# A change to a kernel

A Trainium2 kernel in raw Bass. Each change is traced through the code before it is run; then its result is given, and at the end why.

## The inputs

From the reference program:

~~~python
D_MODEL = 1024
BATCH = 1
SEQ = 1024
DEPTH = 1
HEAD_DIM = 64
BLK = 128
CONV_CH = D_MODEL // 4
CONV_K = 31
SWA_HEADS = 4
SWA_KV_HEADS = 2
SWA_WINDOW = 128
RET_HEADS = 4
RET_QK = 64
RET_V = 128
NSA_HEADS = 4
NSA_CMP_LEN = 32
NSA_CMP_STRIDE = 16
NSA_CMP_HIDDEN = 256
NSA_SLC_LEN = 64
NSA_TOPN = 8
NSA_WINDOW = 512
NSA_FORCE = 1e4
N_EXPERTS = 64
TOP_K = 6
N_GROUPS = 8
TOPK_GROUPS = 4
D_EXPERT = D_MODEL // 4
ROUTE_SCALE = 2.5
MOE_BLK = 128
N_BRANCH = 4
ALPHA = (2 * DEPTH) ** 0.25
BETA = (8 * DEPTH) ** -0.25
LN_EPS = 1e-5
NEG_INF = -1e30
IN_WIDTHS = (
    2 * CONV_CH,
    SWA_HEADS * HEAD_DIM, SWA_KV_HEADS * HEAD_DIM, SWA_KV_HEADS * HEAD_DIM,
    RET_HEADS * RET_QK, RET_HEADS * RET_QK, RET_HEADS * RET_V, RET_HEADS * RET_V,
    NSA_HEADS * HEAD_DIM,
    HEAD_DIM, HEAD_DIM, HEAD_DIM, HEAD_DIM, HEAD_DIM, HEAD_DIM,
    3 * NSA_HEADS,
    N_BRANCH * D_MODEL,
)
kernel_name = 'hybrid_conv_swa_retention_nsa_moe_deepnorm'
~~~

The reference program's inputs, by name, type and shape:

~~~text
x: float32 [1, 1024, 1024]
w_in: float32 [1, 1024, 7308]
conv_dw: float32 [1, 31, 256]
conv_db: float32 [1, 256]
conv_ln_g: float32 [1, 256]
conv_ln_b: float32 [1, 256]
swa_sink: float32 [1, 4]
ret_gn_g: float32 [1, 512]
ret_gn_b: float32 [1, 512]
nsa_pe_k: float32 [1, 32, 64]
nsa_w1_k: float32 [1, 2048, 256]
nsa_w2_k: float32 [1, 256, 64]
nsa_pe_v: float32 [1, 32, 64]
nsa_w1_v: float32 [1, 2048, 256]
nsa_w2_v: float32 [1, 256, 64]
p_conv: float32 [1, 256, 1024]
p_swa: float32 [1, 256, 1024]
p_ret: float32 [1, 512, 1024]
p_nsa: float32 [1, 256, 1024]
w_out: float32 [1, 1024, 1024]
ln1_g: float32 [1, 1024]
ln1_b: float32 [1, 1024]
router_w: float32 [1, 64, 1024]
router_b: float32 [1, 64]
moe_wg: float32 [1, 64, 1024, 256]
moe_wu: float32 [1, 64, 1024, 256]
moe_wd: float32 [1, 64, 256, 1024]
sh_wg: float32 [1, 1024, 256]
sh_wu: float32 [1, 1024, 256]
sh_wd: float32 [1, 256, 1024]
ln2_g: float32 [1, 1024]
ln2_b: float32 [1, 1024]
~~~

## The kernel

This version passes the check below. Parts that the changes do not touch are left out, as marked.

~~~python
from contextlib import ExitStack
# ... lines 2 to 8 stand in the diff
S = 1024
KD = D // P
NT = S // P
HALF = 512
CONV_K, CONV_C = 31, 2
DH = 64
NCMP, CMP_LEN, CMP_STRIDE, CMP_HID = 63, 32, 16, 256
NSLC, SLC = 16, 64
E, NG, TOPG, TOPK, FE = 64, 8, 4, 6, 256
# ... lines 18 to 20 left out
ROUTE = 2.5
# ... lines 22 to 25 left out
MAXB = 128
# ... lines 27 to 33 left out
def constants():
# ... lines 35 to 65 left out
    return {k: np.ascontiguousarray(v, dtype=np.float32) for k, v in out.items()}
def constants_moe():
    r = np.arange(P)[:, None]
    out = {}
# ... lines 70 to 80 stand in the diff
    return {k: np.ascontiguousarray(v, dtype=np.float32) for k, v in out.items()}
def packed(tables):
    at, offs = 0, {}
# ... lines 84 to 242 left out
def bcast(ap, axis, n):
    ap = ap.unsqueeze(axis)
    shape = list(ap.shape)
    shape[axis] = n
    return ap.broadcast_to(shape)
class Order:
    def __init__(self, eng, sem):
        self.eng, self.sem, self.n = eng, sem, 0
# ... lines 251 to 254 left out
def front(nc, d, c_ap, c_at, yt, gates, y_done, half_merged, wo_in, piece_in, sem, keep):
    with ExitStack() as ctx:
        work_at = (nc.sbuf_base + 31) // 32 * 32
        def sb(name, shape, dt=F32):
            return ctx.enter_context(nc.sbuf_tensor(name, shape, dt))
        cst = sb('a_const', [P, c_ap.shape[1]])
        def const(name):
            at, width = c_at[name]
            return cst[:, at:at + width]
# ... lines 264 to 289 left out
        bank = [ctx.enter_context(nc.psum_tensor(f'a_bank{i}', [P, HALF], F32)) for i in range(8)]
# ... lines 291 to 346 left out
        W = work_at
        work = [nc.alloc_sbuf_tensor_at(f'work{i}', [P, KD * S], F32, offset=W + 4 * KD * S * i)[:, :] for i in range(2)]
        merged, w_out = (w.rearrange('p (k s) -> p k s', k=KD) for w in work)
# ... lines 350 to 531 left out
        def _(pe):
            def quarter(q):
                c, h, part = q // 4, q // 2 % 2, q % 2
# ... lines 535 to 556 left out
            for item in SCHEDULE:
# ... lines 558 to 589 left out
                elif what == 'ret_a':
# ... lines 591 to 605 left out
                    for e in range(2):
                        rows = slice(64 * e, 64 * e + 64)
# ... lines 608 to 660 left out
                elif what == 'hidden':
# ... lines 662 to 664 left out
                    for l in range(item[1], item[1] + HID_STEP):
                        for kv in range(2):
                            rows = slice(64 * kv, 64 * kv + 64)
# ... lines 668 to 683 left out
                elif what == 'cmp_score':
# ... lines 685 to 688 left out
                    for h in range(4):
                        rows = slice(64 * (h % 2), 64 * (h % 2) + 64)
# ... lines 691 to 694 left out
                elif what == 'score':
# ... lines 696 to 706 left out
                    L = pr['nb'] * P
                    for at in range(0, L, HALF):
                        w = min(HALF, L - at)
                        for e in range(2):
                            rows = slice(64 * e, 64 * e + 64)
# ... lines 712 to 714 left out
                elif what == 'pv':
# ... lines 716 to 722 left out
                    first = blocks[0] == 0 and kind != 'sel'
# ... lines 724 to 756 left out
        def _(act):
# ... lines 758 to 786 left out
            for item in SCHEDULE:
# ... lines 788 to 868 left out
                elif what == 'exp':
                    u = item[1]
                    (pr, h), s = unit(u), u % SLOTS
                    L = pr['nb'] * P
# ... lines 873 to 915 left out
        def _(dve):
# ... lines 917 to 920 left out
            for item in SCHEDULE:
# ... lines 922 to 995 left out
                elif what == 'ret_b':
# ... lines 997 to 1003 left out
                    else:
                        for e in range(2):
                            rows = slice(64 * e, 64 * e + 64)
# ... lines 1007 to 1046 left out
                elif what == 'max':
                    u = item[1]
                    (pr, h), s = unit(u), u % SLOTS
                    kind, n, L = pr['kind'], pr['n'], pr['nb'] * P
                    if u == 0:
                        order.after(dve.tensor_scalar(sink8[:, :], sink8[:, :], 8.0, None, ALU.mult))
                    table = {'swa': const('dist_swa'), 'win': const('dist_win'), 'sel': dist_n[:, 0:L]}[kind]
                    table = table[:, table.shape[1] - L:]
# ... lines 1055 to 1070 left out
                elif what == 'norm':
                    u = item[1]
                    (pr, h), s = unit(u), u % SLOTS
                    kind, n, L = pr['kind'], pr['n'], pr['nb'] * P
# ... lines 1075 to 1088 left out
                elif what == 'fill' and item[2] == 'pe':
                    dve.wait_ge(fill_out, item[1] + 1)
                    src = kcvc.rearrange('p (i l) -> p l i', l=CMP_STRIDE)
                    for part in range(2):
                        rows = slice(CMP_STRIDE * part, CMP_STRIDE * (part + 1))
# ... lines 1094 to 1144 left out
            for j in range(KD):
                for h in range(2):
# ... lines 1147 to 1157 left out
                                order.after(ins)
                    ins.then_inc(half_merged, 1)
        return work
# ... lines 1161 to 1167 stand in the diff
        x1_n = x1[:, 0:NT * D].rearrange('p (n d) -> p n d', d=D)
        x1_t = x1[:, NT * D + NU * D:2 * NT * D].rearrange('p (t k c) -> p t k c', t=NU, c=P)
        spare = x1[:, 2 * NT * D:2 * NT * D + 2048]
        scores = sb('scores', [P, NT, E])
# ... lines 1172 to 1177 left out
        bank = [ctx.enter_context(nc.psum_tensor(f'e_bank{i}', [P, HALF], F32)) for i in range(8)]
        s_gu = sh[:, 0:4096].rearrange('p (k f) -> p k f', k=KD)
        s_d = sh[:, 4096:6144].rearrange('p (k n) -> p k n', k=2)
        def const(name):
            at, width = c_at[name]
            return cst[:, at:at + width]
# ... lines 1184 to 1187 left out
        hidden, silu, u_sb = (norm1[:, 512 * i:512 * (i + 1)].rearrange('p (s f) -> p s f', s=2) for i in range(3))
        hid_t = [a.rearrange('p (j c) -> p j c', j=2) for a in (norm1[:, 1536:1792], work[:, 2048:2304])]
        n_blk, end_blk, le, ek = (norm1[:, 1792 + 64 * i:1792 + 64 * (i + 1)] for i in range(4))
# ... lines 1191 to 1204 left out
        u_hi = nc.alloc_sbuf_tensor_at('u_hi', [P, 2, 2, 2, FE], F32R, offset=work_at + 4 * 6 * D)
        x_hi = nc.alloc_sbuf_tensor_at('x_g_hi', [P, 2, KD, P], F32R, offset=work_at + 4 * 2 * D)
        x_lo = nc.alloc_sbuf_tensor_at('x_g_lo', [P, 4, P], F32R, offset=sh_at + 16 * D + 16 * P)
        u_lo = [nc.alloc_sbuf_tensor_at(f'u_lo{j}', [P, 2, 2, FE], F32R, offset=at) for j, at in enumerate(
# ... lines 1209 to 1230 stand in the diff
        e_in, s_gu_done = sem('early_in'), sem('s_gu_done')
        x_in = acc_row_in = piece_in
        ln_in, id_in = sem('ln_in'), sem('id_in')
# ... lines 1234 to 1238 left out
        d_hi_ready, d_lo_ready, h_hi_ready = sem('d_hi_ready'), sem('d_lo_ready'), sem('h_hi_ready')
        zero_set, zero_in = sem('zero_set'), sem('zero_in')
        scattered = [sem('scattered0'), sem('scattered1')]
# ... lines 1242 to 1250 stand in the diff
        x_scaled, acc_rest, last_done = sem('x_scaled'), sem('acc_rest'), sem('last_done')
# ... lines 1252 to 1264 stand in the diff
        def trips(eng):
            eng.wait_ge(tab_ready, 1)
            return eng.value_load(table[0:1, 2 * MAXB:2 * MAXB + 1], min_val=1, max_val=MAXB // 2 - 4)
# ... lines 1268 to 1274 stand in the diff
            return u.rearrange('p m k f -> p m (k f)')
        @block.sync
        def _(sp):
# ... lines 1278 to 1286 left out
            def up_landed(s, turn):
                sp.wait_ge(w_gu_in[s], 32 * turn + 32)
                sp.sem_inc(gu_landed, 1)
# ... lines 1290 to 1307 left out
            sp.dma_start(g1, d['ln1_g'].broadcast_to([P, D])).then_inc(ln_in, 16)
            sp.dma_start(b1, d['ln1_b'].broadcast_to([P, D])).then_inc(ln_in, 16)
            sp.dma_start(cst[:, :], consts_moe).then_inc(e_in, 16)
            sp.dma_start(rb[:, :], d['router_b'].broadcast_to([P, E])).then_inc(e_in, 16)
# ... lines 1312 to 1321 left out
            for t in range(NT):
                if t == NT - 1:
                    sp.wait_ge(mix_done, NT)
                    load_up(0, 0)
# ... lines 1326 to 1331 stand in the diff
            up_landed(0, 0)
            up_landed(1, 0)
# ... lines 1334 to 1347 left out
            for k in range(E - 4, E):
                step(k, k % 4, k // 4)
                if k == E - 3:
                    sp.wait_ge(gu_blocks, blocks_until(E - 4) + 2)
# ... lines 1352 to 1361 left out
            for t in range(NT):
                sp.dma_start(rows2[:, t, :], acc[t * P:(t + 1) * P, :]).then_inc(acc_row_in[t], 16)
            for t in range(NT - 1):
                sp.wait_ge(row_done, t + 1)
                sp.dma_start(out[0, t * P:(t + 1) * P, :], rows2[:, t, :]).then_inc(out_stored, 16)
            for h in range(2):
                cols = slice(h * HALF, (h + 1) * HALF)
                sp.wait_ge(last_done, h + 1)
                sp.dma_start(out[0, S - P:S, cols], rows2[:, NT - 1, cols]).then_inc(out_stored, 16)
            sp.wait_ge(out_stored, 16 * (NT + 1))
        @block.gpsimd
        def _(pool):
            def gather(s, blk):
                pool.wait_ge(idx_ready, blk + 1)
                if not isinstance(blk, int) or blk >= 2:
                    pool.wait_ge(xt_done, blk)
                pool.sem_inc(gathers, 1)
                pool.indirect_dma_start(out=x_g[:, s, :], out_offset=None, in_=x1d[:, :],
                                        in_offset=bass.IndirectOffsetOnAxis(ap=idx[:, s:s + 1], axis=0),
                                        bounds_check=S - 1, oob_is_err=False).then_inc(gathered[s], 16)
            def shared_hidden(t):
                s = t % 2
                pool.wait_ge(s_silu, t + 1)
                if t >= 2:
# ... lines 1386 to 1404 stand in the diff
                        gather(k, k)
                pool.wait_ge(s_y, t + 1)
                pool.tensor_tensor(s_acc[:, s, :], s_acc[:, s, :], s_row[:, s, :], ALU.add).then_inc(s_acc_ready, 1)
                pool.wait_ge(s_acc_ready, t + 1)
                pool.dma_start(acc[t * P:(t + 1) * P, :], s_acc[:, s, :]).then_inc(acc_in[s], 16)
# ... lines 1410 to 1414 left out
            def body(b, s, i, ahead=True):
# ... lines 1416 to 1418 left out
                pool.wait_ge(so_ready, b + 2)
                pool.wait_ge(scattered[s], 16 * i + 16)
                pool.sem_inc(gathers, 1)
                pool.indirect_dma_start(out=(acc, acc_odd)[s][:, :], out_offset=bass.IndirectOffsetOnAxis(ap=idx_out[:, s:s + 1], axis=0),
# ... lines 1423 to 1429 stand in the diff
            for s in range(2):
                body(2 * n + s, s, n, ahead=False)
# ... lines 1432 to 1436 left out
            for t in range(NT):
                pool.wait_ge(acc_row_in[t], 48)
                pool.dma_start(out=rows2[:, t, :], in_=acc_odd[t * P:(t + 1) * P, :], accum_op=ALU.add).then_inc(odd_in[t], 16)
            pool.wait_ge(ln_in2, 32)
            for t in range(NT - 1):
                pool.wait_ge(gained, t + 1)
                pool.tensor_tensor(rows2[:, t, :], rows2[:, t, :], b2, ALU.add).then_inc(row_done, 1)
        @block.tensor
        def _(pe):
# ... lines 1446 to 1455 left out
            def shared_up(t, part=None):
                s = t % 2
                if t >= 2 and part != 1:
                    pe.wait_ge(s_silu, t - 1)
                for k in range(KD) if part is None else range(4 * part, 4 * part + 4):
                    ins = pe.matmul(bank[s][:, :], turned_x1(t)[:, k, :], (s_gu if t < NU else tail_gu)[:, k, :], start=k == 0,
                                    stop=k == KD - 1)
                if part != 0:
                    ins.then_inc(s_gu_done, 1)
# ... lines 1465 to 1488 left out
            def up(blk, s, e, part):
                if part == 0:
                    pe.wait_ge(gu_landed, e + 1)
                    pe.wait_ge(xgt_ready, blk + 1)
                    pe.wait_ge(h_ready, blk + 1)
                split = part == 1 and not (isinstance(blk, int) and blk == 0)
                if split:
                    pe.wait_ge(u_lo_dve, 3 * blk)
                out = bank[s][:, :].rearrange('p (m f) -> p m f', m=2)
                for k in range(4 * part, 4 * part + 4):
                    if split:
                        j, i = divmod(k - 4, 2)
                        hi, lo = x_hi[:, s, k, :], x_lo[:, k - 4, :]
                        pe.matmul(out, hi, u_hi[:, j, :, i, :], start=False, stop=False)
                        pe.matmul(out, hi, u_lo[j][:, :, i, :], start=False, stop=False)
                        ins = pe.matmul(out, lo, u_hi[:, j, :, i, :], start=False, stop=k == KD - 1)
                    else:
                        ins = pe.matmul(out, x_gt[:, s, k, :],
                                        w_gu[:, bass.ds(e & 3, 1), :, k, :].rearrange('p a m f -> p (a m) f'),
                                        start=k == 0, stop=k == KD - 1)
                if part == 1:
                    ins.then_inc(gu_blocks, 1)
            def down(b, s):
                pe.wait_ge(d_lo_ready, 2 * b + 2)
                pe.wait_ge(ht_ready, b + 2)
                pe.wait_ge(y_act, b + 1)
                for h in range(2):
                    cols = slice(h * HALF, (h + 1) * HALF)
                    for j in range(2):
                        for i, (x, w) in enumerate(((h_hi, d_hi), (h_hi, d_lo), (h_lo, d_hi))):
# ... lines 1519 to 1534 stand in the diff
                ins = pe.matmul(o, const('before'), mask[:, n, :], start=True, stop=n == 0)
                if n:
# ... lines 1537 to 1543 stand in the diff
                if t:
                    pe.wait_ge(scored, t)
                for k in range(KD):
                    ins = pe.matmul(bank[6][:, t * E:(t + 1) * E], turned_x1(t)[:, k, :], r_t[:, k, :],
# ... lines 1548 to 1557 left out
            def blocks():
                pe.wait_ge(ek_done, 1)
                for i in range(2):
                    pe.matmul(bank[5][0:1, i * MAXB:(i + 1) * MAXB], ek[:, i:i + 1], ident, start=True, stop=True)
                pe.matmul(bank[5][0:1, 2 * MAXB:2 * MAXB + 1], ek[:, 2:3], const('ones')[:, 0:1], start=True,
                          stop=True).then_inc(tab_done, 1)
# ... lines 1564 to 1578 left out
            pe.wait_ge(half_merged, 2 * KD)
            pe.wait_ge(wo_in, 64)
# ... lines 1581 to 1593 left out
            pe.wait_ge(pre_read, NT - 1)
            shared_up(0)
            router(NT - 2)
            counts(NT - 4)
            turn_x1(NT - 1)
            counts(NT - 3)
            shared_up(1, 0)
            router(NT - 1)
            shared_up(1, 1)
            shared_turn(0)
            shared_up(2, 0)
            counts(NT - 2)
            counts(NT - 1)
            shared_up(2, 1)
            shared_down(0)
            blocks()
# ... lines 1610 to 1618 stand in the diff
            shared_down(2)
            shared_turn(3)
# ... lines 1621 to 1634 stand in the diff
                    ins = pe.transpose(bank[6][:, j * P:(j + 1) * P],
                                       hidden[:, s, :].rearrange('p (c k) -> p k c', k=2)[:, j, :], ident)
                ins.then_inc(ht_done, 1)
                if not ahead1:
                    pe.wait_ge(tail_in, 48)
# ... lines 1640 to 1648 stand in the diff
                down(b, s)
            turn(1, 1, 16)
            pe.wait_ge(words_ready, 1)
# ... lines 1652 to 1669 left out
        def _(act):
# ... lines 1671 to 1677 left out
            def up_high(slot, j):
                act.activation(up_part(u_hi[:, j, :, :, :]), up_weights(slot, j), ACT.Copy).then_inc(u_hi_ready, 1)
# ... lines 1680 to 1743 left out
            def tail_gated(t):
                act.wait_ge(s_gu_done, t + 1)
                act.activation(silu[:, t % 2, :], bank[t % 2][:, 0:FE], ACT.Silu).then_inc(s_silu, 1)
# ... lines 1747 to 1756 left out
            def body(b, s, i, ahead1=True, ahead=True):
                w = word_of(act, b)
                down_high(b, w & 63)
                act.wait_ge(ht_done, b + 3)
                act.activation(h_hi, bank[6][:, 0:2 * P].rearrange('p (j c) -> p j c', j=2), ACT.Copy
                               ).then_inc(h_hi_ready, 1)
                if ahead1:
                    gated(b + 1, 1 - s)
# ... lines 1765 to 1774 stand in the diff
                act.activation(y_out[:, s, HALF:D], bank[3][:, :], ACT.Copy).then_inc(y_act, 1)
            act.wait_ge(words_ready, 1)
# ... lines 1777 to 1782 left out
            def deviation(t):
                act.wait_ge(mv_done2, t + 1)
                act.activation(sd[:, t % 2:t % 2 + 1], mv[:, t % 2, 1:2], ACT.Sqrt, bias=eps[:, 0:1]).then_inc(sd_done2, 1)
# ... lines 1786 to 1812 left out
        def _(dve):
# ... lines 1814 to 1818 left out
            def normed1(t):
                s, row = t % 2, x1_n[:, t, :]
# ... lines 1821 to 1835 left out
                dve.tensor_tensor(row, row, b1, ALU.add).then_inc(x1_done, 1)
            def chosen(n):
# ... lines 1838 to 1852 left out
                X(dve.match_replace(cut, top, cand, -3e38))
                X(dve.tensor_scalar(mask[:, n, :], cut[:, 0:E], -3e38, None, ALU.is_equal))
                if n:
                    dve.tensor_tensor(run[:, n, :], run[:, n - 1, :], mask[:, n, :], ALU.add).then_inc(mask_done, 1)
# ... lines 1857 to 1888 stand in the diff
            X(dve.reduce_sum(n_blk[:, :], c8, AX.X))
            X(dve.memset(end_blk[:, :], 1.0))
            X(dve.tensor_tensor_scan(le[:, :], end_blk[:, :], n_blk[:, :], 0.0, ALU.mult, ALU.add))
            dve.tensor_copy(ends[:, :], le[0:1, :])
            X(dve.tensor_scalar(end_blk[:, :], le[:, :], const('row'), None, ALU.is_le))
            X(dve.reduce_sum(ek[:, 0:1], end_blk[:, :], AX.X))
            X(dve.tensor_tensor(end_blk[:, :], end_blk[:, :], n_blk[:, :], ALU.mult))
            X(dve.reduce_sum(ek[:, 1:2], end_blk[:, :], AX.X))
# ... lines 1897 to 1947 stand in the diff
                dve.tensor_tensor(up_part(u_lo[0]), up_weights(slot, 0), up_part(u_hi[:, 0, :, :, :]).bitcast(F32),
                                  ALU.subtract).then_inc(u_lo_dve, 1)
                dve.wait_ge(u_hi_ready, 2 * blk)
                dve.tensor_tensor(up_part(u_lo[1]), up_weights(slot, 1), up_part(u_hi[:, 1, :, :, :]).bitcast(F32),
                                  ALU.subtract).then_inc(u_lo_dve, 1)
            def row_low(blk, s):
                dve.wait_ge(xgt_ready, blk + 1)
                dve.tensor_tensor(x_lo[:, :, :], bank[5][:, :].rearrange('p (k c) -> p k c', k=4),
                                  x_hi[:, s, 4:8, :].bitcast(F32), ALU.subtract).then_inc(u_lo_dve, 1)
            def down_low(b, slot):
                for j in range(2):
                    dve.wait_ge(d_hi_ready, 2 * b + j + 1)
                    dve.tensor_tensor(d_lo[:, j, :], w_d[:, bass.ds(slot, 1), j, :].rearrange('p a f -> p (a f)'),
                                      d_hi[:, j, :].bitcast(F32), ALU.subtract).then_inc(d_lo_ready, 1)
                dve.wait_ge(h_hi_ready, b + 1)
                dve.tensor_tensor(h_lo, bank[6][:, 0:2 * P].rearrange('p (j c) -> p j c', j=2), h_hi.bitcast(F32),
# ... lines 1964 to 2001 stand in the diff
            def tail_hidden(t):
                dve.wait_ge(s_silu, t + 1)
                dve.tensor_tensor(hidden[:, t % 2, :], bank[t % 2][:, FE:2 * FE], silu[:, t % 2, :], ALU.mult
# ... lines 2005 to 2007 left out
            dve.wait_ge(ht_done, 2 * n + 3)
            tail_hidden(4)
            dve.wait_ge(ht_done, 2 * n + 4)
# ... lines 2011 to 2013 left out
            dve.wait_ge(ln_in2, 32)
            def scales(t):
                s = t % 2
                dve.wait_ge(sd_done2, t + 1)
# ... lines 2018 to 2023 left out
            for t in range(NT):
# ... lines 2025 to 2039 left out
                dve.bn_aggr(mv[:, s, :], stats[:, s, :, :]).then_inc(mv_done2, 1)
# ... lines 2041 to 2047 left out
            for h in range(2):
                cols = slice(h * HALF, (h + 1) * HALF)
                X(dve.tensor_tensor(rows2[:, NT - 1, cols], rows2[:, NT - 1, cols], g2[:, cols], ALU.mult))
                dve.tensor_tensor(rows2[:, NT - 1, cols], rows2[:, NT - 1, cols], b2[:, cols], ALU.add).then_inc(last_done, 1)
def program(nc, d, consts, c_at, consts_moe, e_at, out):
    yt = nc.dram_tensor('yt', (10, P, S), F32, kind='Internal').ap()
# ... lines 2054 to 2059 stand in the diff
        d = dict(d, ident=consts_moe[:, e_at['ident'][0]:e_at['ident'][0] + P])
        used = []
        def sem_mixers(name):
            used.append(nc.alloc_semaphore(name=name))
            return used[-1]
        y_done, half_merged, wo_in, piece_in = sem('y_done'), sem('half_merged'), sem('wo_in'), [sem(f'piece_in{i}') for i in range(8)]
        work = front(nc, d, consts, c_at, yt, gates, y_done, half_merged, wo_in, piece_in, sem_mixers, sem)
        for i in range(2):
            rings_at = (nc.sbuf_base + 31) // 32 * 32
            ctx.enter_context(nc.sbuf_tensor(f'held{i}', [P, KD * S], F32))
        merged, w_out = (w.rearrange('p (k s) -> p k s', k=KD) for w in work)
        assert nc.sbuf_base == rings_at + 4 * KD * S
# ... lines 2072 to 2078 stand in the diff
    nc = bacc.Bacc('TRN2', target_bir_lowering=False, num_devices=1)
    (c_tab, c_at), (e_tab, e_at) = packed(constants()), packed(constants_moe())
    arrays = {f'in_{k}': np.ascontiguousarray(inputs[k]) for k in IN_NAMES}
# ... lines 2082 to 2087 left out
~~~

## The check

Each version is built for the chip and then run in the instruction-level simulator with its race detector on. The run must end, and the outputs must be finite and agree with the reference within bounds. A version can fail by a data race, a semaphore race, a deadlock, NaN or inf, wrong values, a read of memory that it has not written, or a refusal by the build. The simulator fills memory that was never written with NaN and refuses most reads of bytes that still belong to an earlier tile. The race detector takes semaphore waits and drains, with what follows from them, as order. Queue order serves between TensorE's matmuls and transposes, except in the row-tile case below; on another engine it does not order a compute instruction's write after an earlier compute instruction's read, whatever the distance. It also counts as data races, when nothing orders them, two engines on one PSUM bank and 32-partition quadrant, reads included; two matmuls from different row tiles of one tiling mode into one bank and quadrant; and two Pool instructions in which different Q7 cores both read or both write the same 16 partitions, the cores being counted from each operand's start partition. A wait on an engine's compute instruction covers its earlier compute instructions. Most reads of SBUF or PSUM bytes last written under another tensor's name are refused, padding included.

## Change 1, to the kernel above

~~~diff
--- before.py
+++ after.py
@@ -2,7 +2,7 @@
 import numpy as np
 import concourse.bass as bass
 from concourse import mybir
-F32, F32R, I32, BF16 = mybir.dt.float32, mybir.dt.float32r, mybir.dt.int32, mybir.dt.bfloat16
+F32, F32R, I32 = mybir.dt.float32, mybir.dt.float32r, mybir.dt.int32
 ALU, ACT, AX = mybir.AluOpType, mybir.ActivationFunctionType, mybir.AxisListType
 P = 128
 D = 1024
@@ -70,11 +70,9 @@
     out['ident'] = np.eye(P)
     out['before'] = (r < np.arange(P)[None, :])
     out['ones'] = np.ones((P, P))
-    out['rank'] = np.tile(np.arange((NT + 1) * P)[None, :], (P, 1))
-    out['tile_tok'] = np.tile(P * np.arange(NT)[None, :] - 1024.0, (P, 1))
+    out['token'] = P * np.arange(NT)[None, :] + r
     out['row'] = r
-    out['neg_row'] = -1.0 * r
-    out['row_dummy'] = r + 1024.0
+    out['expert1'] = np.tile(np.arange(E)[None, :] + 1.0, (P, 1))
     out['even'] = (r % 2 == 0) & (r > 0)
     out['steps'] = np.tile(np.where(np.arange(8) > 0, P * np.arange(8), -1)[None, :], (P, 1))
     out['lower'] = np.tile((np.arange(8)[None, :] < np.arange(8)[:, None]).reshape(1, -1), (P, 1))
@@ -1161,7 +1159,7 @@
 CMP_FILL = next(item[1] for item in SCHEDULE if item[0] == 'fill' and item[2] == 'cmp')
 EARLY_LOADS = 16 * 5
 SPLIT = [(0, 2), (2, 4), (4, 8), (8, 10)]
-def back(nc, d, c_at, merged, w_out, work, rings_at, half_merged, wo_in, piece_in, consts_moe, x1d, acc, acc_odd, x1, out, sem):
+def back(nc, d, c_at, merged, w_out, work, rings_at, half_merged, wo_in, piece_in, consts_moe, x1d, acc, acc_odd, slots, x1, out, sem):
     with ExitStack() as ctx:
         def sb(name, shape, dt=F32):
             return ctx.enter_context(nc.sbuf_tensor(name, shape, dt))
@@ -1209,22 +1207,21 @@
             (sh_at + 20 * D, spare_at))]
         x_gt = work[:, 2048:4096].rearrange('p (s k c) -> p s k c', s=2, c=P)
         g2, b2 = (w_gu[:, 1, 1, 4 * i:4 * i + 4, :].rearrange('p k f -> p (k f)') for i in range(2))
-        zero_at = (nc.sbuf_base + 31) // 32 * 32
-        one_hot = sb('one_hot', [P, 2, NT, P], BF16)
-        assert nc.sbuf_base == zero_at + 4 * D
-        zero = nc.alloc_sbuf_tensor_at('zero', [P, D], F32, offset=zero_at)[:, :]
-        mask, run, pos = (spare[:, 512 * i:512 * (i + 1)].rearrange('p (n e) -> p n e', n=NT) for i in range(3))
+        zero = sb('zero', [P, D])[:, :]
+        slots_sb = sb('slots_sb', [P, (NT + 1) * E, 2], I32)
+        mask, run = (spare[:, 512 * i:512 * (i + 1)].rearrange('p (n e) -> p n e', n=NT) for i in range(2))
+        picked = spare[:, 1024:1024 + TOPK * E].rearrange('p (i e) -> p i e', i=TOPK)
         small = lambda at, width: spare[:, 1536 + at:1536 + at + width]
-        biased, t8, cand, cut, gate_w = small(0, E), small(64, E), small(128, E + 2), small(194, E + 2), small(260, E)
+        biased, t8, cand, cut, key = small(0, E), small(64, E), small(128, E + 2), small(194, E + 2), small(260, E)
         gs, cut_g, top_g, top, g_sum = small(324, 12), small(336, 12), small(348, 8), small(356, 8), small(364, 1)
+        key_top, gate6 = small(366, 8), small(374, TOPK)
         steps = work[:, 0:512].rearrange('p (e s) -> p e s', s=8)
-        info = sb('info', [P, NT, E, 6], BF16)
+        entry, place = sb('entry', [P, NT, TOPK, 2], I32), sb('place', [P, NT, TOPK], I32)
         table, ends = sb('table', [1, 2 * MAXB + 1], I32), sb('ends', [1, E], I32)
-        words = sb('words', [1, MAXB - 4], I32)
-        table_f, words_f = work[0:1, 3072:3072 + 2 * MAXB], work[0:1, 3072 + 2 * MAXB:3072 + 3 * MAXB - 4]
-        found, idx_f = sb('found', [P, 2, 6]), sb('idx_f', [P, 1])
-        row_gate = sb('row_gate', [P, 4])
-        idx_kept, idx, idx_out = sb('idx_kept', [P, 2], I32), sb('idx', [P, 2], I32), sb('idx_out', [P, 2], I32)
+        words = sb('words', [1, MAXB - 2], I32)
+        table_f = work[0:1, 3072:3072 + 2 * MAXB]
+        row_gate = sb('row_gate', [P, 2])
+        idx, idx_out = sb('idx', [P, 2], I32), sb('idx_out', [P, 2], I32)
         rows2 = x1[:, NT * D:2 * NT * D].rearrange('p (n d) -> p n d', d=D)
         tail_t = u_sb.rearrange('p s (j c) -> p s j c', j=2)
         scale, shift = sb('ln2_scale', [P, NT]), sb('ln2_shift', [P, NT])
@@ -1242,9 +1239,9 @@
         odd_in = [sem(f'odd_in{t}') for t in range(NT)]
         words_ready, u_hi_ready, u_lo_pool, u_lo_dve = (sem('words_ready'), sem('u_hi_ready'), sem('u_lo_pool'),
                                                         sem('u_lo_dve'))
-        d_order, mask_done, pos_done, ek_done, tab_done, tab_ready, route_ready = (
-            sem('d_order'), sem('mask_done'), sem('pos_done'), sem('ek_done'), sem('tab_done'), sem('tab_ready'),
-            sem('route_ready'))
+        d_order, mask_done, counted, ek_done, tab_done, tab_ready, placed, slots_put, slots_in, slots_set = (
+            sem('d_order'), sem('mask_done'), sem('counted'), sem('ek_done'), sem('tab_done'), sem('tab_ready'),
+            sem('placed'), sem('slots_put'), sem('slots_in'), sem('slots_set'))
         s_silu, s_h, s_ht, s_ht_out, s_down, s_y, s_acc_ready = (
             sem(n) for n in ('s_silu', 's_h', 's_ht', 's_ht_out', 's_down', 's_y', 's_acc_ready'))
         acc_in = [sem('acc_in0'), sem('acc_in1')]
@@ -1252,13 +1249,13 @@
         w_gu_in, w_d_in = ([sem(f'{n}{i}') for i in range(4)] for n in ('w_gu_in', 'w_d_in'))
         gathered = [sem('gathered0'), sem('gathered1')]
         gu_landed, d_landed, gu_blocks, d_blocks = sem('gu_landed'), sem('d_landed'), sem('gu_blocks'), sem('d_blocks')
-        oh_ready, idx_done, idx_ready, xt_done, xgt_ready, sg_ready, h_ready, ht_done, ht_ready, \
+        idx_ready, gate_ready, xt_done, xgt_ready, sg_ready, h_ready, ht_done, ht_ready, \
             y_act, gathers, so_ready = (
-                sem(n) for n in ('oh_ready', 'idx_done', 'idx_ready', 'xt_done', 'xgt_ready', 'sg_ready',
+                sem(n) for n in ('idx_ready', 'gate_ready', 'xt_done', 'xgt_ready', 'sg_ready',
                                  'h_ready', 'ht_done', 'ht_ready', 'y_act', 'gathers', 'so_ready'))
         scale_done, normed, gained = sem('scale_done'), sem('normed'), sem('gained')
-        ln_in2, mv_done2, sd_done2, row_done, out_stored, f_order = (
-            sem(n) for n in ('ln_in2', 'mv_done2', 'sd_done2', 'row_done', 'out_stored', 'f_order'))
+        ln_in2, mv_done2, sd_done2, row_done, out_stored = (
+            sem(n) for n in ('ln_in2', 'mv_done2', 'sd_done2', 'row_done', 'out_stored'))
         block = ctx.enter_context(nc.Block())
         CREDIT = ((gu_blocks, 2), (d_blocks, 2), (h_ready, 2), (ht_done, 2), (y_act, 1), (xt_done, 1),
                   (ht_ready, 1), (so_ready, 1))
@@ -1268,7 +1265,7 @@
         def expert_of(eng, b):
             return eng.value_load(table[0:1, bass.ds(b, 1)], min_val=0, max_val=E - 1)
         def word_of(eng, c):
-            return eng.value_load(words[0:1, bass.ds(c, 1)], min_val=0, max_val=9 * 2 ** 18 - 1)
+            return eng.value_load(words[0:1, bass.ds(c, 1)], min_val=0, max_val=2 ** 20 - 1)
         def up_weights(slot, j):
             return w_gu[:, bass.ds(slot, 1), :, 4 + 2 * j:6 + 2 * j, :].rearrange('p a m k f -> p (a m) (k f)')
         def up_part(u):
@@ -1326,6 +1323,9 @@
                 sp.wait_ge(x1_done, t + 1)
                 sp.dma_start(x1d[t * P:(t + 1) * P, :], x1_n[:, t, :]).then_inc(x1_stored, 16)
             load_up(1, 1)
+            sp.wait_ge(slots_put, 16 * NT * TOPK)
+            sp.dma_start(slots_sb[:, 0:NT * E, :].rearrange('p (j e) w -> p j (e w)', e=E),
+                         slots.rearrange('(j p e) w -> p j (e w)', j=NT, e=E)).then_inc(slots_in, 16)
             for t in range(NU, NT):
                 sp.wait_ge(x_scaled, t - NU + 1)
                 sp.dma_start(acc[t * P:(t + 1) * P, :], x1_n[:, t, :]).then_inc(acc_rest, 16)
@@ -1386,19 +1386,37 @@
                     pool.wait_ge(s_ht, t - 1)
                 pool.tensor_tensor(hidden[:, s, :], silu[:, s, :], u_sb[:, s, :], ALU.mult).then_inc(s_h, 1)
             pool.memset(zero, 0.0).then_inc(zero_set, 1)
+            pool.memset(slots_sb[:, :, 0], 4 * S)
+            pool.memset(slots_sb[:, :, 1], 0).then_inc(slots_set, 1)
             pool.wait_ge(zero_set, 1)
+            pool.wait_ge(slots_set, 1)
+            pool.dma_start(slots.rearrange('(p c) w -> p (c w)', p=P),
+                           slots_sb[:, 0:NT * E, :].rearrange('p c w -> p (c w)')).then_inc(zero_in, 16)
             pool.wait_ge(mix_done, 1)
             pool.dma_start(x1d[S:S + P, :], zero).then_inc(zero_in, 16)
             pool.dma_start(acc[S:S + P, :], zero).then_inc(scattered[0], 16)
             pool.dma_start(acc_odd[S:S + P, :], zero).then_inc(scattered[1], 16)
             for t in range(NT):
                 pool.dma_start(acc_odd[t * P:(t + 1) * P, :], zero).then_inc(zero_in, 16)
+            def place_rows(n):
+                pool.wait_ge(placed, n + 1)
+                for i in range(TOPK):
+                    pool.indirect_dma_start(out=slots[:, :],
+                                            out_offset=bass.IndirectOffsetOnAxis(ap=place[:, n, i:i + 1], axis=0),
+                                            in_=entry[:, n, i, :], in_offset=None, bounds_check=S * E - 1,
+                                            oob_is_err=False).then_inc(slots_put, 16)
+            pool.wait_ge(zero_in, 16 * NT + 32)
+            for n in range(NT - 2):
+                place_rows(n)
             pool.wait_ge(mix_done, NT)
             shared_hidden(0)
             for t in range(NU):
                 s = t % 2
                 if t + 1 < NU:
                     shared_hidden(t + 1)
+                if t == 0:
+                    place_rows(NT - 2)
+                    place_rows(NT - 1)
                 if t == 1:
                     pool.wait_ge(x1_stored, 16 * NT)
                     for k in range(2):
@@ -1423,7 +1441,6 @@
                                         in_=y_out[:, s, :], in_offset=None, bounds_check=S - 1, oob_is_err=False,
                                         compute_op=ALU.add
                                         ).then_inc(scattered[s], 16)
-            pool.wait_ge(zero_in, 16 * NT + 16)
             with pool.Fori(0, n) as i:
                 for s in range(2):
                     body(2 * i + s, s, i)
@@ -1519,16 +1536,6 @@
                             ins = pe.matmul(bank[2 + h][:, :], x[:, j, :], w[:, j, cols], start=j == 0 and i == 0,
                                             stop=j == 1 and i == 2)
                 ins.then_inc(d_blocks, 1)
-            def find(blk, s, e):
-                if isinstance(blk, int):
-                    pe.wait_ge(route_ready, 1)
-                pe.wait_ge(oh_ready, blk + 1)
-                if not isinstance(blk, int) or blk >= 1:
-                    pe.wait_ge(idx_ready, blk)
-                for t in range(NT):
-                    ins = pe.matmul(bank[7][:, 8 * s:8 * s + 6], one_hot[:, s, t, :],
-                                    info[:, t, bass.ds(e, 1), :].rearrange('p a b -> p (a b)'), start=t == 0, stop=t == NT - 1)
-                ins.then_inc(idx_done, 1)
             def counts(n):
                 pe.wait_ge(mask_done, n + 1)
                 o = bank[7][:, n * E:(n + 1) * E]
@@ -1537,7 +1544,7 @@
                     ins = pe.matmul(o, const('ones'), run[:, n - 1, :], start=False, stop=True)
                 if n == NT - 1:
                     ins = pe.matmul(bank[5][:, 0:E], const('ones'), run[:, n, :], start=True, stop=True)
-                    ins.then_inc(pos_done, 1)
+                ins.then_inc(counted, 1)
             def router(t):
                 pe.wait_ge(r_ready, 1)
                 pe.wait_ge(x1_t_out, t + 1)
@@ -1610,9 +1617,7 @@
             shared_turn(1)
             shared_up(3, 0)
             n = trips(pe)
-            e_first = [expert_of(pe, blk) for blk in range(3)]
-            find(0, 0, e_first[0])
-            find(1, 1, e_first[1])
+            e_first = expert_of(pe, 0)
             shared_up(3, 1)
             shared_down(1)
             shared_turn(2)
@@ -1621,14 +1626,12 @@
             shared_down(3)
             pe.wait_ge(s_ht_out, NU)
             turn(0, 0, 16)
-            find(2, 0, e_first[2])
             for part in range(2):
-                up(0, 0, e_first[0], part)
+                up(0, 0, e_first, part)
             pe.wait_ge(s_y, NU)
             def body(b, s, i, ahead1=True, ahead=True):
                 if ahead1:
-                    w = word_of(pe, b + 1)
-                    e_up, e_find = w & 63, (w >> 6) & 63
+                    e_up = word_of(pe, b + 1) & 63
                 pe.wait_ge(h_ready, b + 3)
                 pe.wait_ge(ht_ready, b + 1)
                 for j in range(2):
@@ -1640,9 +1643,6 @@
                     shared_up(NU)
                 if ahead1:
                     up(b + 1, 1 - s, e_up, 0)
-                if ahead:
-                    find(b + 3, 1 - s, e_find)
-                if ahead1:
                     up(b + 1, 1 - s, e_up, 1)
                 if ahead:
                     turn(b + 2, s, 16 * i + 32)
@@ -1765,10 +1765,10 @@
                 else:
                     tail_gated(NU)
                 if ahead:
-                    act.wait_ge(gu_landed, ((w >> 6) & 63) + 1)
-                    up_high((w >> 6) & 3, 0)
+                    act.wait_ge(gu_landed, ((w >> 10) & 63) + 1)
+                    up_high((w >> 10) & 3, 0)
                     turned(b + 2, s)
-                    up_high((w >> 6) & 3, 1)
+                    up_high((w >> 10) & 3, 1)
                 act.wait_ge(d_blocks, b + 3)
                 act.wait_ge(scattered[s], 16 * i + 16)
                 act.activation(y_out[:, s, 0:HALF], bank[2][:, :], ACT.Copy)
@@ -1857,32 +1857,35 @@
                 else:
                     dve.tensor_copy(run[:, 0, :], mask[:, 0, :]).then_inc(mask_done, 1)
                 dve.wait_ge(mask_done, n + 1)
-            def weighed(n):
-                X(dve.tensor_tensor(gate_w, scores[:, n, :], mask[:, n, :], ALU.mult))
-                X(dve.reduce_sum(g_sum, gate_w, AX.X))
+            def put(n):
+                dve.wait_ge(counted, n + 1)
+                X(dve.scalar_tensor_tensor(key, bank[7][:, n * E:(n + 1) * E], float(E), const('expert1'), ALU.mult, ALU.add))
+                X(dve.tensor_tensor(key, key, mask[:, n, :], ALU.mult))
+                X(dve.max(key_top, key))
+                X(dve.tensor_tensor(picked, bcast(key, 1, TOPK), bcast(key_top[:, 0:TOPK], 2, E), ALU.is_equal))
+                X(dve.tensor_tensor(picked, picked, bcast(scores[:, n, :], 1, TOPK), ALU.mult))
+                X(dve.reduce_sum(gate6, picked, AX.X))
+                X(dve.reduce_sum(g_sum, gate6, AX.X))
                 X(dve.reciprocal(g_sum, g_sum))
-                X(dve.tensor_scalar(gate_w, gate_w, g_sum, ROUTE, ALU.mult, ALU.mult))
-                for part in (3, 4, 5):
-                    X(dve.tensor_copy(info[:, n, :, part], gate_w))
-                    if part < 5:
-                        X(dve.tensor_tensor(gate_w, gate_w, info[:, n, :, part], ALU.subtract))
+                dve.tensor_scalar(place[:, n, :], key_top[:, 0:TOPK], -1.0, None, ALU.add)
+                dve.tensor_scalar(entry[:, n, :, 1].bitcast(F32), gate6, g_sum, ROUTE, ALU.mult, ALU.mult).then_inc(placed, 1)
             dve.wait_ge(half_merged, 2 * KD)
             dve.wait_ge(ln_in, 32)
             for t in range(NT):
                 normed1(t)
                 if t == 1:
                     dve.wait_ge(e_in, EARLY_LOADS)
-                    dve.tensor_copy(info[:, :, :, 0], bcast(const('tile_tok'), 2, E))
-                    dve.tensor_copy(info[:, :, :, 1], bcast(const('row').broadcast_to([P, NT]), 2, E))
-                    dve.memset(info[:, :, :, 2], 1.0)
+                    dve.tensor_copy(entry[:, :, :, 0], bcast(const('token'), 2, TOPK))
                 if t >= 2:
                     chosen(t - 2)
-                    weighed(t - 2)
+                if t >= 4:
+                    put(t - 4)
             chosen(NT - 2)
-            weighed(NT - 2)
+            put(NT - 4)
+            put(NT - 3)
             chosen(NT - 1)
-            weighed(NT - 1)
-            dve.wait_ge(pos_done, 1)
+            put(NT - 2)
+            put(NT - 1)
             c8 = steps
             X(dve.tensor_copy(le[:, :], bank[5][:, 0:E]))
             X(dve.tensor_tensor(c8, bcast(le[:, :], 2, 8), bcast(const('steps'), 1, E), ALU.is_gt))
@@ -1897,51 +1900,28 @@
             X(dve.tensor_scalar(ek[:, 3:4], ek[:, 0:1], float(E), 8.0, ALU.is_ge, ALU.mult))
             X(dve.tensor_tensor(ek[:, 1:2], const('row'), ek[:, 1:2], ALU.subtract))
             X(dve.tensor_scalar(ek[:, 1:2], ek[:, 1:2], ek[:, 3:4], 8.0, ALU.max, ALU.min))
-            X(dve.tensor_scalar(ek[:, 1:2], ek[:, 1:2], float(P), None, ALU.mult))
             X(dve.tensor_scalar(ek[:, 2:3], ek[:, 3:4], 8.0, const('even'), ALU.is_lt, ALU.mult))
-            dve.tensor_scalar(ek[:, 0:1], ek[:, 0:1], float(E - 1), None, ALU.min).then_inc(ek_done, 1)
-            X(dve.scalar_tensor_tensor(pos, bank[7][:, :].rearrange('p (n e) -> p n e', n=NT), 4096.0, mask, ALU.add,
-                                       ALU.mult))
-            dve.tensor_scalar(pos, pos, -4096.0, None, ALU.add)
+            X(dve.tensor_scalar(ek[:, 0:1], ek[:, 0:1], float(E - 1), None, ALU.min))
+            dve.scalar_tensor_tensor(ek[:, 1:2], ek[:, 1:2], float(E), ek[:, 0:1], ALU.mult, ALU.add).then_inc(ek_done, 1)
             dve.wait_ge(tab_done, 1)
             dve.tensor_copy(table[:, :], bank[5][0:1, 0:2 * MAXB + 1]).then_inc(tab_ready, 1)
             n = trips(dve)
-            dve.nop().then_inc(route_ready, 1)
-            def one_hots(blk, s, w=None):
-                if w is None:
-                    e = expert_of(dve, blk)
-                    first = dve.value_load(table[0:1, bass.ds(blk + MAXB, 1)], min_val=0, max_val=NT * P)
-                else:
-                    e, first = (w >> 12) & 63, (w >> 18).with_bounds(min_val=0, max_val=NT) * P
-                ranks = const('rank')[:, bass.ds(first, P)]
-                if not isinstance(blk, int) or blk >= 2:
-                    dve.wait_ge(idx_done, blk - 1)
-                dve.tensor_tensor(one_hot[:, s, :, :], bcast(ranks, 1, NT),
-                                  pos[:, :, bass.ds(e, 1)].broadcast_to([P, NT, P]), ALU.is_equal).then_inc(oh_ready, 1)
-            def keep_rows(s):
-                dve.tensor_copy(row_gate[:, 2 + s:3 + s], row_gate[:, s:s + 1])
-                return dve.tensor_copy(idx_kept[:, s:s + 1], idx[:, s:s + 1])
-            def rows(blk, s):
-                dve.wait_ge(idx_done, blk + 1)
+            def slot_word(column, slot):
+                return slots_sb[:, bass.ds(slot.with_bounds(min_val=0, max_val=(NT + 1) * E - 1), 1), column:column + 1].rearrange(
+                    'p a w -> p (a w)')
+            def take_idx(blk, s, slot):
                 if not isinstance(blk, int) or blk >= 2:
                     dve.wait_ge(xt_done, blk)
-                    if not isinstance(blk, int):
-                        dve.wait_ge(so_ready, blk - 2)
-                    keep_rows(s)
-                wait_f(dve.tensor_copy(found[:, s, :], bank[7][:, 8 * s:8 * s + 6]), blk, 1)
-                wait_f(dve.scalar_tensor_tensor(idx_f[:, :], found[:, s, 2:3], const('neg_row'), found[:, s, 0:1],
-                                                ALU.mult, ALU.add), blk, 2)
-                dve.reduce_sum(row_gate[:, s:s + 1], found[:, s, 3:6], AX.X)
-                dve.tensor_scalar(idx[:, s:s + 1], idx_f[:, :], found[:, s, 1:2], const('row_dummy'), ALU.add, ALU.add
-                                  ).then_inc(idx_ready, 1)
-            def wait_f(ins, blk, k):
-                ins.then_inc(f_order, 1)
-                dve.wait_ge(f_order, 2 * blk + k)
+                dve.tensor_copy(idx[:, s:s + 1], slot_word(0, slot)).then_inc(idx_ready, 1)
+            def take_gate(blk, s, slot):
+                if not isinstance(blk, int) or blk >= 2:
+                    dve.wait_ge(h_ready, blk + 1)
+                dve.tensor_copy(row_gate[:, s:s + 1], slot_word(1, slot).bitcast(F32)).then_inc(gate_ready, 1)
             def hide(blk, s):
                 dve.wait_ge(sg_ready, blk + 1)
                 dve.wait_ge(ht_done, blk + 1)
-                dve.wait_ge(idx_ready, blk + 3)
-                dve.scalar_tensor_tensor(hidden[:, s, :], bank[s][:, FE:2 * FE], row_gate[:, 2 + s:3 + s], silu[:, s, :],
+                dve.wait_ge(gate_ready, blk + 1)
+                dve.scalar_tensor_tensor(hidden[:, s, :], bank[s][:, FE:2 * FE], row_gate[:, s:s + 1], silu[:, s, :],
                                          ALU.mult, ALU.mult).then_inc(h_ready, 1)
             def up_low(blk, slot):
                 dve.wait_ge(u_hi_ready, 2 * blk - 1)
@@ -1964,38 +1944,34 @@
                                   ALU.subtract).then_inc(ht_ready, 1)
             def body(b, s, i, ahead1=True, ahead=True):
                 w = word_of(dve, b)
+                if ahead:
+                    v = word_of(dve, b + 1) >> 10
+                    take_idx(b + 3, 1 - s, v)
                 down_low(b, w & 3)
-                if ahead:
-                    rows(b + 3, 1 - s)
-                elif ahead1:
-                    dve.wait_ge(so_ready, b + 1)
-                    keep_rows(1 - s).then_inc(idx_ready, 1)
                 if ahead1:
                     hide(b + 1, 1 - s)
                 if ahead:
-                    one_hots(b + 4, s, w)
+                    take_gate(b + 3, 1 - s, v)
                     row_low(b + 2, s)
-                    up_low(b + 2, (w >> 6) & 3)
+                    up_low(b + 2, (w >> 10) & 3)
                 dve.wait_ge(scattered[s], 16 * i + 16)
-                dve.tensor_copy(idx_out[:, s:s + 1], idx_kept[:, s:s + 1]).then_inc(so_ready, 1)
-            dve.wait_ge(zero_in, 16 * NT + 16)
-            one_hots(0, 0)
-            one_hots(1, 1)
+                dve.tensor_copy(idx_out[:, s:s + 1], slot_word(0, w & 1023)).then_inc(so_ready, 1)
             X(dve.tensor_copy(table_f, bank[5][0:1, 0:2 * MAXB]))
-            rows(0, 0)
-            rows(1, 1)
-            L = MAXB - 4
-            X(dve.scalar_tensor_tensor(words_f, table_f[:, 2:2 + L], 64.0, table_f[:, 0:L], ALU.mult, ALU.add))
-            X(dve.scalar_tensor_tensor(words_f, table_f[:, 4:4 + L], 4096.0, words_f, ALU.mult, ALU.add))
-            dve.scalar_tensor_tensor(words[:, :], table_f[:, MAXB + 4:MAXB + 4 + L], 2048.0, words_f, ALU.mult, ALU.add
-                                     ).then_inc(words_ready, 1)
-            one_hots(2, 0)
-            rows(2, 0)
-            up_low(1, expert_of(dve, 1) & 3)
+            L = MAXB - 2
+            dve.scalar_tensor_tensor(words[:, :], table_f[:, MAXB + 2:2 * MAXB], 1024.0, table_f[:, MAXB:MAXB + L], ALU.mult,
+                                     ALU.add).then_inc(words_ready, 1)
+            dve.wait_ge(words_ready, 1)
+            w = word_of(dve, 0)
+            v = word_of(dve, 1)
+            dve.wait_ge(slots_in, 16)
+            for k, slot in enumerate((w & 1023, v & 1023)):
+                take_idx(k, k, slot)
+                take_gate(k, k, slot)
+            take_idx(2, 0, w >> 10)
+            up_low(1, v & 3)
             hide(0, 0)
-            one_hots(3, 1)
+            take_gate(2, 0, w >> 10)
             row_low(1, 1)
-            dve.wait_ge(words_ready, 1)
             with dve.Fori(0, n) as i:
                 for s in range(2):
                     body(2 * i + s, s, i)
@@ -2054,6 +2030,7 @@
     gates = nc.dram_tensor('gates', (KD, 4, P, S), F32, kind='Internal').ap()
     x1d = nc.dram_tensor('x1d', (S + P, D), F32, kind='Internal').ap()
     acc, acc_odd = (nc.dram_tensor(k, (S + P, D), F32, kind='Internal').ap() for k in ('acc', 'acc_odd'))
+    slots = nc.dram_tensor('slots', (S * E, 2), I32, kind='Internal').ap()
     with ExitStack() as ctx:
         def sem(name):
             return ctx.enter_context(nc.semaphore(name))
@@ -2072,7 +2049,7 @@
         x1 = ctx.enter_context(nc.sbuf_tensor('x1', [P, 2 * KD * S + 2048], F32))
         nc.clear_and_free_semaphores(used)
         nc.all_engine_barrier()
-        back(nc, d, e_at, merged, w_out, work[0], rings_at, half_merged, wo_in, piece_in, consts_moe, x1d, acc, acc_odd, x1, out, sem)
+        back(nc, d, e_at, merged, w_out, work[0], rings_at, half_merged, wo_in, piece_in, consts_moe, x1d, acc, acc_odd, slots, x1, out, sem)
 def kernel(**inputs):
     import concourse.bacc as bacc
     from concourse.bass_utils import run_bass_kernel_spmd
~~~

### Trace

1. The hunks, in order.
   - Imports and constants: BF16 goes; `token` and `expert1` replace `rank`, `tile_tok`, `neg_row` and `row_dummy`.
   - `back` takes a DRAM tensor `slots` of (S*E, 2) int32.
   - SBUF: `zero` becomes its own tensor. `slots_sb` [128, 576, 2], `entry` and `place` are new. `one_hot`, `info`, `found`, `idx_f`, `idx_kept` and `pos` go. `picked`, `key`, `key_top` and `gate6` lie in `spare`.
   - Semaphores: `counted`, `placed`, `slots_put`, `slots_in`, `slots_set` and `gate_ready` are new. `pos_done`, `route_ready`, `oh_ready`, `idx_done` and `f_order` go.
   - SP loads `slots` into `slots_sb`. Pool fills `slots`, then scatters 48 times.
   - PE loses `find`; `counts(n)` increments `counted` for every n.
   - ACT and PE take the next expert from a new word layout.
   - DVE gains `put`, `take_idx`, `take_gate`; `weighed`, `one_hots`, `rows` and `keep_rows` go.

2. Space. The removed `one_hot` (4096 bytes) and `info` (6144) total 10240 bytes per partition. New are `zero` at 4096 (it lay over `one_hot`), `slots_sb` at 576*8 = 4608, `entry` at 384 and `place` at 192: 9280. No growth there. In `spare`, `picked` ends at 1024+384 = 1408, below 1536; `gate6` ends at 380 of 512. These fit.

3. Arithmetic of the slot. Key = rank*64 + e + 1, zeroed off the mask; the six largest are distinct and nonzero, so place = rank*64 + e, at most 1023*64+63 = 65535 = S*E-1. The load view `(j p e) w` puts rank j*128+p in column j*64+e of partition p. `ek[:, 1:2]` is clamp(block)*64 + expert. A surplus block gives 8*64+63 = 575, inside 576 columns, and those last columns keep 4*S and gate 0 from the Pool memsets. A word is slot + 1024*next slot, below 2^20, exact in fp32. `& 63` of a slot gives the expert. All consistent.

4. Are `slots` and `slots_sb` written before they are read? The two memsets end in `slots_set`, waited before the fill DMA. `zero_in` now collects 1 fill + 1 `x1d` + 8 `acc_odd` = 10 increments = 160 = 16*8+32, the value waited for before any scatter. SP then waits for 16*48 on `slots_put`, which follows the fill, so its overwrite of `slots_sb` comes after the fill's read. DVE waits `slots_in` 16 before the first `take_idx`. Closed by those waits.

5. Deadlock through Pool's place? `place_rows(0..5)` precedes `shared_hidden(0)`, so PE's `shared_turn(0)` depends on put(5). put(5) needs `counted` 6, from `counts(NT - 3)`, which PE issues before `shared_turn(0)`. DVE's chosen(6) before it needs `router(NT - 2)`, also earlier. put(6) and put(7) need `counts(NT - 2)` and `counts(NT - 1)`, after shared_up(2, 0); that waits for `s_silu` 1, from the activation side. Pool calls place_rows(6) only after shared_hidden(1), which does not need them. No cycle appears in the printed order; the earlier `counts` calls are in left-out lines.

6. The loop. `take_idx(b+3)` waits `xt_done` b+3; with the credit of 1 that is turns 0 to b+1, and the turn of b+1, the previous user of that slot, was issued by PE in trip b-1. `take_gate(b+3)` follows hide(b+1) and waits `h_ready` b+4; with credit 2, that is hides 0 to b+1. In the prologue take_gate(2) waits 3, which is hide(0). At the last trips `ahead=False` skips both, and hide finds its gate already counted. `idx_out` reads `slots_sb`, which nothing rewrites, so the removed `keep_rows` waits have no remaining object.

7. Empty slots carry 4*S = 4096, above the bounds limit of 1023; the old dummy indices r+1024 were above it too, so the skipped rows behave alike. The initial content of `x_g` is set in left-out lines.

8. PSUM bank 7 is now read in a new place. `counts(n)` writes `o = bank[7][:, n * E:(n + 1) * E]` on all 128 partitions. `put(n)` reads `bank[7][:, n * E:(n + 1) * E]` on DVE, after `dve.wait_ge(counted, n + 1)`. Formerly DVE read bank 7's counts only once `pos_done` had come, after the last of them. Can `counts(n+1)` write while `put(n)` reads?

9. Trip n = 6. DVE runs chosen(7), which increments `mask_done` to 8, then put(6), which waits `counted` 7. PE runs `counts(NT - 2)`, increments `counted` to 7, and goes straight to `counts(NT - 1)`, whose only wait is `pe.wait_ge(mask_done, n + 1)` = 8. That increment comes from DVE before put(6). Nothing PE waits for comes after put(6)'s read. So PE's matmul into columns 448-511 of bank 7 and DVE's read of columns 384-447 are unordered, on one bank and all four quadrants.

10. Do disjoint columns save it? The Trainium skill's PSUM page says bank accesses by two engines collide whatever the columns, and that semaphores must guard by bank and quadrant. The check counts this as a data race as well. Is the opposite order forced anywhere? put(6) would have to wait for `counted` 8; it waits for 7. `X` holds DVE's own later instructions, not PE.

11. A middle trip: n = 4. put(4) waits `counted` 5, after chosen(6) has already been issued. `counts(5)` needs `mask_done` 6, from chosen(5) at t = 7, also earlier than put(4). So counts(5) against put(4) is open in the same way, as is counts(6) against put(5), since `mask_done` 7 precedes both puts. The last, put(7), has no later count and is clean.

12. Weighing. The new routing arithmetic, addresses, fills and loop waits come out consistent. The per-tile reads of bank 7 lack any wait on PE's side, an absence present on every schedule and met before the expert loop. No earlier build refusal or hang was found. The forecast is a data race on PSUM bank 7 between `counts(n+1)` and `put(n)`.

Verdict before the run: it fails with a data race (chance of passing: 6 in 100).

### Result

The version failed with a data race.

~~~text
PsumBankConflict: PSUM bank conflict (core 0): PE WRITE(e_bank7) and the earlier DVE READ(e_bank7) both use PSUM bank 7, partitions 0-31, and nothing orders them: the earlier instruction is DVE instruction #1331 and engine PE is only synchronized with DVE instructions through #1301.
Prior Instruction I-12268 : DVE TensorScalarPtr wait:S[counted]>=1 out=[dt.float32@x1_set+18180:[[18432, 128], [1, 64]]] in=[dt.float32@e_bank7_set:[[512, 128], [1, 64]], 64, dt.float32@e_const_set+393:[[530, 128], [1, 64]]] op0=AluOpType.mult reverse0=False op1=AluOpType.add reverse1=False apply_transpose=False is_tensor_scalar_addr=False is_scalar_tensor_tensor=True is_tensor_tensor_scan=False negate_second_output=False  update:S[d_order]++1
Current Instruction I-10842 :  PE Matmult wait:S[mask_done]>=2 out=[dt.float32@e_bank7_set+64:[[512, 128], [1, 64]]] in=[dt.float32@x1_set+16448:[[18432, 128], [1, 64]], dt.float32@e_const_set+128:[[530, 128], [1, 128]]] start_tensor_calc=True stop_tensor_calc=False tile_size=(128, 128) tile_position=(0, 0) 
~~~

## Trying a fix

Steps 8 to 11 found it: the message's earlier DVE read waiting `counted` >= 1 is `put(0)`, and the PE write waiting `mask_done` >= 2 is `counts(1)`, at column 64 of bank 7. A repair can make each count wait for the previous put; `placed` already reports that.

~~~diff
--- before.py
+++ after.py
@@ -1539,4 +1539,6 @@
             def counts(n):
                 pe.wait_ge(mask_done, n + 1)
+                if n:
+                    pe.wait_ge(placed, n)
                 o = bank[7][:, n * E:(n + 1) * E]
                 ins = pe.matmul(o, const('before'), mask[:, n, :], start=True, stop=n == 0)
~~~

`placed` reaches n only when `put(n - 1)` ends, which covers its read of bank 7, so every later count is ordered. The risk is a deadlock: `counts(1)` to `counts(3)` stand in left-out lines and likely trail the routers that `put` needs by a trip. In the printed tail `counts(5)` to `counts(7)` find their routers and counts issued earlier, so no cycle shows there. A fault hidden in the scatters or the expert loop remains possible. Chance of passing: 75 in 100.

The patched version passed the check.

The pass confirms that `pe.wait_ge(placed, n)` closes the race and that no deadlock comes of it, also at the left-out calls of `counts` over which the forecast guessed; the patched version was not run on a chip. It cures the fault with somewhat more order than needed: `placed` comes nine DVE instructions after the read of bank 7, so a later count no longer overlaps the rest of the previous `put`.

## Why change 1 failed

The deciding rule is in the check and on the PSUM page of the Trainium skill: bank and quadrant count, not columns. Before the change, `dve.wait_ge(pos_done, 1)` kept DVE's read behind the last of the counts. By that page, a TensorE write overlapping a VectorE read raises `PSUM_COLLISION` and mostly gives the reader wrong data. A chip is therefore harmed when the two overlap (not run); wrong ranks would give wrong places.

The trace in hindsight. Steps 8 to 10 decided it. The message shows a trip that the trace did not work by hand; it used n = 6 and n = 4.

Step 11 is likely false in "as is counts(6) against put(5)". Pool passes `pool.wait_ge(placed, n + 1)` for n = 5 before `shared_hidden(0)`, and PE issues counts(6) after `shared_turn(0)`. Step 5 had itself said that this turn "depends on put(5)", so the pair is likely ordered already, through the left-out body of `shared_turn`. The pairs put(4) with counts(5) and put(6) with counts(7) were open. Step 12's "lack any wait on PE's side" is then too wide for the same pair.

Step 3 is false in its "next slot": `words` takes 1024 times `table_f[:, MAXB + 2:2 * MAXB]`, so the upper field of word b is the slot of block b+2, two blocks on. Step 5 rests partly on left-out lines. The pass of the patched version supports the slot arithmetic for the check.

To carry over. When a read of a PSUM bank is moved from after the last matmul into that bank to between matmuls, look for a wait on PE's side, direct or through another engine, that puts each later matmul into the same quadrants of the bank after the read, even when the columns are disjoint; a wait of the reader on the producer gives only one direction.
